# Attention value product moved from split float32r operands to plain fp32 matmuls, one per KV head, with smaller operand buffers

A Trainium2 kernel in raw Bass, reviewed for correctness before it was run.

## The reference

~~~python
import jax
import jax.numpy as jnp
from jax import lax
import numpy as np
D_MODEL = 1024
BATCH = 1
SEQ = 2048
DEPTH = 1
CHUNK = 64
N_META = 16
HEAD_DIM = 64
N_Q_HEADS = 16
N_KV_HEADS = 2
Q_PER_KV = N_Q_HEADS // N_KV_HEADS
ATTN_WIDTH = N_Q_HEADS * HEAD_DIM
KV_WIDTH = N_KV_HEADS * HEAD_DIM
WINDOW = 128
WINDOW_CHUNKS = WINDOW // CHUNK
ROT_DIM = HEAD_DIM // 4
ROPE_THETA = 500000.0
POOL_WINDOWS = (2, 4, 8, 16)
N_POOL_GROUPS = len(POOL_WINDOWS)
POOL_WIDTH = D_MODEL
POOL_GROUP_DIM = POOL_WIDTH // N_POOL_GROUPS
MIX_WIDTH = ATTN_WIDTH + POOL_WIDTH
SPLIT_SIZES = (ATTN_WIDTH, KV_WIDTH, KV_WIDTH, ATTN_WIDTH, POOL_WIDTH, POOL_WIDTH)
IN_WIDTH = sum(SPLIT_SIZES)
SPLIT_POINTS = tuple(int(s) for s in np.cumsum(SPLIT_SIZES)[:-1])
EPS = 1e-6
NEG_INF = -1e30
kernel_name = "hymba_swa_sink_pool_hybrid"
def rms_norm(x, gain):
    xf = x.astype(jnp.float32)
    y = xf * lax.rsqrt(jnp.mean(xf * xf, axis=-1, keepdims=True) + EPS)
    return (y * gain.astype(jnp.float32)).astype(x.dtype)
def partial_rotary(x, pos):
    half = ROT_DIM // 2
    inv_freq = ROPE_THETA ** (-jnp.arange(half, dtype=jnp.float32) * (2.0 / ROT_DIM))
    ang = pos.astype(jnp.float32)[:, None] * inv_freq[None, :]
    cos = jnp.cos(ang)[None, :, None, :]
    sin = jnp.sin(ang)[None, :, None, :]
    xr = x[..., :ROT_DIM].astype(jnp.float32)
    x1, x2 = xr[..., :half], xr[..., half:]
    rot = jnp.concatenate([x1 * cos - x2 * sin, x2 * cos + x1 * sin], axis=-1)
    return jnp.concatenate([rot.astype(x.dtype), x[..., ROT_DIM:]], axis=-1)
def sink_attention(q, k, v, valid, sinks):
    s = jnp.einsum("bnqhgd,bnkhd->bnhgqk", q, k, preferred_element_type=jnp.float32)
    s = s.astype(jnp.float32) * (HEAD_DIM ** -0.5)
    s = jnp.where(valid[None, :, None, None, None, :], s, NEG_INF)
    sink = sinks.astype(jnp.float32).reshape(N_KV_HEADS, Q_PER_KV)[None, None, :, :, None, None]
    m = jnp.maximum(jnp.max(s, axis=-1, keepdims=True), sink)
    p = jnp.exp(s - m)
    denom = jnp.sum(p, axis=-1, keepdims=True) + jnp.exp(sink - m)
    p = (p / denom).astype(v.dtype)
    return jnp.einsum("bnhgqk,bnkhd->bnqhgd", p, v)
def chunked_window_attention(q, k, v, sinks):
    b, L = q.shape[0], q.shape[1]
    n_chunks = (L - N_META) // CHUNK
    q = q.reshape(b, L, N_KV_HEADS, Q_PER_KV, HEAD_DIM)
    q_meta, q_real = q[:, :N_META], q[:, N_META:]
    k_meta, k_real = k[:, :N_META], k[:, N_META:]
    v_meta, v_real = v[:, :N_META], v[:, N_META:]
    o_meta = sink_attention(q_meta[:, None], k_meta[:, None], v_meta[:, None],
                            jnp.ones((1, N_META), dtype=bool), sinks)[:, 0]
    q_c = q_real.reshape(b, n_chunks, CHUNK, N_KV_HEADS, Q_PER_KV, HEAD_DIM)
    k_c = k_real.reshape(b, n_chunks, CHUNK, N_KV_HEADS, HEAD_DIM)
    v_c = v_real.reshape(b, n_chunks, CHUNK, N_KV_HEADS, HEAD_DIM)
    chunk_idx = jnp.arange(n_chunks)
    meta_shape = (b, n_chunks, N_META, N_KV_HEADS, HEAD_DIM)
    k_parts = [jnp.broadcast_to(k_meta[:, None], meta_shape)]
    v_parts = [jnp.broadcast_to(v_meta[:, None], meta_shape)]
    valid_parts = [jnp.ones((n_chunks, N_META), dtype=bool)]
    for shift in range(WINDOW_CHUNKS - 1, -1, -1):
        pad = ((0, 0), (shift, 0), (0, 0), (0, 0), (0, 0))
        k_parts.append(jnp.pad(k_c, pad)[:, :n_chunks])
        v_parts.append(jnp.pad(v_c, pad)[:, :n_chunks])
        valid_parts.append(jnp.broadcast_to((chunk_idx >= shift)[:, None], (n_chunks, CHUNK)))
    k_win = jnp.concatenate(k_parts, axis=2)
    v_win = jnp.concatenate(v_parts, axis=2)
    valid = jnp.concatenate(valid_parts, axis=1)
    o_real = sink_attention(q_c, k_win, v_win, valid, sinks)
    o_real = o_real.reshape(b, n_chunks * CHUNK, N_KV_HEADS, Q_PER_KV, HEAD_DIM)
    o = jnp.concatenate([o_meta, o_real], axis=1)
    return o.reshape(b, L, ATTN_WIDTH)
def multiscale_pool_mixer(u, w_pool, pool_scale):
    b, L = u.shape[0], u.shape[1]
    uf = u.astype(jnp.float32).reshape(b, L, N_POOL_GROUPS, POOL_GROUP_DIM)
    cs = jnp.pad(jnp.cumsum(uf, axis=1), ((0, 0), (1, 0), (0, 0), (0, 0)))
    t = jnp.arange(L)
    means = []
    for g, w in enumerate(POOL_WINDOWS):
        lo = jnp.maximum(t + 1 - w, 0)
        csg = cs[:, :, g]
        win_sum = csg[:, 1:] - csg[:, lo]
        count = (t + 1 - lo).astype(jnp.float32)[None, :, None]
        means.append(win_sum / count)
    pooled = jnp.stack(means, axis=2) - uf
    mixed = jnp.einsum("blgc,gcd->blgd", pooled, w_pool.astype(jnp.float32))
    return (mixed.reshape(b, L, POOL_WIDTH) * pool_scale.astype(jnp.float32)).astype(u.dtype)
def setup_inputs(seed: int = 0) -> dict:
    key = jax.random.key(seed)
    ks = jax.random.split(key, 9)
    f32 = jnp.float32
    x = jax.random.normal(ks[0], (BATCH, SEQ, D_MODEL), f32)
    meta_tokens = jax.random.normal(ks[1], (N_META, D_MODEL), f32)
    norm_gain = 1.0 + 0.02 * jax.random.normal(ks[2], (DEPTH, D_MODEL), f32)
    w_in = jax.random.normal(ks[3], (DEPTH, D_MODEL, IN_WIDTH), f32) * (D_MODEL ** -0.5)
    attn_sinks = jax.random.normal(ks[4], (DEPTH, N_Q_HEADS), f32)
    w_pool = jax.random.normal(ks[5], (DEPTH, N_POOL_GROUPS, POOL_GROUP_DIM, POOL_GROUP_DIM), f32) * (POOL_GROUP_DIM ** -0.5)
    pool_scale = 1.0 + 0.1 * jax.random.normal(ks[6], (DEPTH, POOL_WIDTH), f32)
    w_out = jax.random.normal(ks[7], (DEPTH, MIX_WIDTH, D_MODEL), f32) * (MIX_WIDTH ** -0.5)
    final_norm_gain = 1.0 + 0.02 * jax.random.normal(ks[8], (D_MODEL,), f32)
    return {"x": x, "meta_tokens": meta_tokens, "norm_gain": norm_gain, "w_in": w_in,
            "attn_sinks": attn_sinks, "w_pool": w_pool, "pool_scale": pool_scale,
            "w_out": w_out, "final_norm_gain": final_norm_gain}
def reference(x, meta_tokens, norm_gain, w_in, attn_sinks, w_pool, pool_scale, w_out, final_norm_gain):
    b = x.shape[0]
    meta = jnp.broadcast_to(meta_tokens[None].astype(x.dtype), (b, N_META, D_MODEL))
    h = jnp.concatenate([meta, x], axis=1)
    L = h.shape[1]
    pos = jnp.arange(L, dtype=jnp.int32)
    for layer in range(DEPTH):
        z = rms_norm(h, norm_gain[layer])
        proj = jnp.einsum("bld,de->ble", z, w_in[layer])
        q, k, v, g_attn, u_pool, g_pool = jnp.split(proj, SPLIT_POINTS, axis=-1)
        q = partial_rotary(q.reshape(b, L, N_Q_HEADS, HEAD_DIM), pos)
        k = partial_rotary(k.reshape(b, L, N_KV_HEADS, HEAD_DIM), pos)
        v = v.reshape(b, L, N_KV_HEADS, HEAD_DIM)
        o_attn = chunked_window_attention(q, k, v, attn_sinks[layer])
        o_pool = multiscale_pool_mixer(u_pool, w_pool[layer], pool_scale[layer])
        gated = jnp.concatenate([jax.nn.silu(g_attn) * o_attn, jax.nn.silu(g_pool) * o_pool], axis=-1)
        h = h + jnp.einsum("ble,ed->bld", gated, w_out[layer])
    return rms_norm(h, final_norm_gain)[:, N_META:]
_drawn_inputs = setup_inputs
def setup_inputs(seed=0):
    import zlib
    import numpy as np
    out = dict(_drawn_inputs(seed))
    spreads = {}
    factors = {'meta_tokens': 2.77, 'norm_gain': 5.472, 'attn_sinks': 8.0, 'final_norm_gain': 2.996}
    for name, (base, spread) in spreads.items():
        noise = np.random.default_rng([zlib.crc32(name.encode()), seed]).standard_normal(out[name].shape)
        drawn = base * np.exp(spread * noise) if base else spread * noise
        out[name] = jnp.asarray(drawn.astype(out[name].dtype))
    for name, factor in factors.items():
        out[name] = (out[name] * factor).astype(out[name].dtype)
    return out
~~~

## The kernel before

This version passed the check below.

Parts that the change does not touch are left out, as marked.

~~~python
from contextlib import ExitStack
import numpy as np
import concourse.bass as bass
from concourse import mybir
F32 = mybir.dt.float32
F32R = mybir.dt.float32r
ACT = mybir.ActivationFunctionType
ALU = mybir.AluOpType
AXX = mybir.AxisListType.X
P = 128
D = 1024
KT = D // P
SEQ = 2048
META = 16
CH = 64
HD = 64
HALVES = 2
TOK = SEQ // HALVES
NTT = TOK // P
NCH = TOK // CH
TB = 512
NTB = TOK // TB
HT = 8
PT = 8
NG = 4
KEYS = META + 2 * CH
KPITCH = KEYS + META
META0 = 2 * CH
EPS = 1e-6
SOFTMAX_STEPS = 3
WARM = 36
SCALE = HD ** -0.5
PRE = 32
A_TILES = 2 + 2 * HT
GROUP_BLOCKS = 4
B_BLOCKS = NG * GROUP_BLOCKS
C_STEPS = HT + PT
TG = 2
TPG = NTT // TG
C_BLOCKS = TG * C_STEPS
BLOCKS = A_TILES + B_BLOCKS + C_BLOCKS
USES = A_TILES + B_BLOCKS
FREES = HT + 2 * NG
def build(nc, x, meta, wa, wu, wb, wp, wo, gain_n, gain_f, consts, ident_d, rot, rot_meta, out):
    wc = nc.dram_tensor("wc", (NG, 2, P, KT * P), F32, kind="Internal").ap()
    ctx = ExitStack()
    with ctx:
        base = 16512
        arena = ctx.enter_context(nc.sbuf_tensor("arena", [P, (229344 - base - 64) // 4], F32))
# ... lines 50 to 68 left out
        meta_rows = at(g_at, "meta_rows", [META, D])
        qk, qk_at = place("qk", [P, NCH, 1 + HT, CH])
        gates = at(g_at, "gates_all", [P, HT + PT, TOK])
        wraw, _ = place("wraw", [P, 2, 1024])
        wsplit, _ = place("wsplit", [P, 2, 2, 1024], F32R)
        pooled, pool_at = place("pooled", [P, 2, TOK])
        cursor[0] = pool_at + 16 * TOK
        cos_t = at(pool_at, "cos_t", [P, TOK])
        sin_t = at(pool_at + 4096, "sin_t", [P, TOK])
        gainn = at(pool_at + 8192, "gainn", [P, D])
        swapped = at(pool_at + 12288, "swapped", [P, TOK])
        junk = at(pool_at + 12288, "junk", [P, D])
        probs = at(pool_at + 8192, "probs", [P, 4, 2 * KEYS])
        r_at = cursor[0]
        pth, pth_at = place("pth", [P, 2, TB], F32R)
        ptl, _ = place("ptl", [P, 2, TB], F32R)
        ptm, _ = place("ptm", [P, TB], F32R)
        gsl_first, _ = place("gsl_first", [P, TB], F32R)
        pmeta, _ = place("pmeta", [P, 4, 2, META])
        km, _ = place("km", [P, META])
        kms, _ = place("kms", [P, META])
        vm, _ = place("vm", [P, META])
        vmm, _ = place("vmm", [P, 2 * META])
        mprod, _ = place("mprod", [P, 2 * P])
        assert cursor[0] <= r_at + 4 * 4096
        xr = at(r_at, "xr", [P, 4, D])
        cursor[0] = r_at + 4 * 4096
        ubuf, u_at = place("ubuf", [P, PRE + TOK])
        rotsrc = at(u_at, "rotsrc", [P, TOK])
        gsh = at(u_at, "gsh", [P, 2, TB], F32R)
        wsum, wsum_at = place("wsum", [P, META + TOK])
        gsl = at(wsum_at, "gsl", [P, 2, TB], F32R)
        cph = at(u_at, "cph", [P, 2, 2 * 2 * P], F32R)
        cpl = at(wsum_at, "cpl", [P, 2, 2 * 2 * P], F32R)
        vtok, vtok_at = place("vtok", [P, NTT, P])
        gainf = at(vtok_at, "gainf", [P, D])
        cpraw = at(vtok_at, "cpraw", [P, 2, 2 * 2 * P])
        kw, _ = place("kw", [P, KPITCH])
        warm, _ = place("warm", [P, KPITCH], F32R)
        vh, _ = place("vh", [P, 4, HD], F32R)
        vl, _ = place("vl", [P, 4, HD], F32R)
        vmeta, _ = place("vmeta", [P, P], F32R)
        ident, _ = place("ident", [P, P])
        halo, _ = place("halo", [P, PT, META])
        zm, _ = place("zm", [P, KT, 2, META], F32R)
        cst, _ = place("cst", [P, 32])
        rotm, _ = place("rotm", [P, 2, META])
        stat, _ = place("stat", [P, 72])
        small, _ = place("small", [P, 16])
        assert cursor[0] <= 229344, cursor[0]
        sinks, pscale = cst[:, 10:18], cst[:, 18:26]
        wh, wl = wsplit[:, :, 0, :], wsplit[:, :, 1, :]
        mx, negm, sarg, esink = (stat[:, 8 * i:8 * i + 8] for i in range(4))
# ... lines 122 to 126 left out
        ps = ctx.enter_context(nc.psum_tensor("ps", [P, 8, TB], F32))
        OB, SPARE, PB = 4, 5, (6, 7)
        PTB, PTM = (SPARE, OB), PB[0]
        def sem(name):
            return ctx.enter_context(nc.semaphore(name))
# ... lines 132 to 147 left out
        pb_free = [sem(f"pb_free{i}") for i in range(2)]
        rot_in, rot_sw, rot_sin, rot_cos, rot_done = (sem("rot_" + n) for n in ("in", "sw", "sin", "cos", "done"))
        v_in, v_t, v_tok = sem("v_in"), sem("v_t"), sem("v_tok")
        vmm_r, vm_t, vm_hi, vm_done = sem("vmm_r"), sem("vm_t"), sem("vm_hi"), sem("vm_done")
        m_prod, m_sb, m_done, m_ev = sem("m_prod"), sem("m_sb"), sem("m_done"), sem("m_ev")
        km_sw, km_chain, km_done = sem("km_sw"), sem("km_chain"), sem("km_done")
        tanh_r = sem("tanh_r")
        s_done, s_mask, s_max, s_negm, s_sarg, s_exp = (sem("s_" + n) for n in ("done", "mask", "max", "negm", "sarg", "exp"))
        d_sum, d_rcp, p_ready, t_done = sem("d_sum"), sem("d_rcp"), sem("p_ready"), sem("t_done")
        pt_hi, pt_lo = sem("pt_hi"), sem("pt_lo")
        o_done, o_gate = sem("o_done"), sem("o_gate")
        ks_in = sem("ks_in")
        vw_hi, vw_lo = sem("vw_hi"), sem("vw_lo")
        u_in, u_sum, u_pool, u_halo = (sem("u_" + n) for n in ("in", "sum", "pool", "halo"))
        gs_hi, gs_lo, gs_first = sem("gs_hi"), sem("gs_lo"), sem("gs_first")
        c_done, h_add = sem("c_done"), sem("h_add")
        f_ssq, f_std, f_rstd, f_out = sem("f_ssq"), sem("f_std"), sem("f_rstd"), sem("f_out")
        zero_r = sem("zero_r")
        eps_r = sem("eps_r")
        psc_r = sem("psc_r")
        cu_in = [sem(f"cu_in{i}") for i in range(4)]
        cp_in = [sem(f"cp_in{i}") for i in range(2)]
        cu_hi, cu_lo, cp_hi, cp_lo = sem("cu_hi"), sem("cu_lo"), sem("cp_hi"), sem("cp_lo")
        cm_done, cm_sb = sem("cm_done"), sem("cm_sb")
        wc_out = [sem(f"wc_out{i}") for i in range(2)]
# ... lines 173 to 183 left out
        LAST_BLOCK = BLOCKS * HALVES - 1
        CREDIT = 1
        def score_tile(u, kv):
            return ps[:, 2 * kv + u // 2, u % 2 * KEYS:u % 2 * KEYS + KEYS]
        def settle(eng):
# ... lines 189 to 214 left out
        def _(sp):
            def load(b, slot, src, size=1024, slot_first=False):
                if not slot_first:
                    sp.wait_ge(w_lo, b - 1)
# ... lines 219 to 258 left out
                sp.wait_ge(f_out, NTT * (HALVES - 1) + TPG + t + 1)
                sp.dma_start(out[HALVES - 1, TPG + t], rows[1][:, t, :]).then_inc(out_last, 16)
            sp.wait_ge(out_last, 16 * TPG)
        @block.gpsimd
        def _(pool):
            gp = nc.gpsimd
            gp.memset(warm[:, :].bitcast(F32), 0.0).then_inc(zero_r, 1)
            gp.dma_start(ident[:, :], ident_d).then_inc(ident_in, 16)
            gp.dma_start(cst[:, :], consts).then_inc(const_in, 16)
            gp.dma_start(rotm[:, :, :], rot_meta).then_inc(const_in, 16)
            gp.dma_start(meta_rows[:, :], meta).then_inc(meta_in, 16)
            gp.memset(kw[:, :], 0.0).then_inc(s_done, CREDIT)
            gp.memset(vh[:, :, :].bitcast(F32), 0.0).then_inc(o_gate, CREDIT)
            gp.memset(vl[:, :, :].bitcast(F32), 0.0).then_inc(o_done, CREDIT)
            def load_tables(h):
                gp.dma_start(cos_t[:, :], rot[h, 0]).then_inc(rot_tab, 16)
                gp.dma_start(sin_t[:, :], rot[h, 1]).then_inc(rot_tab, 16)
            def store_rows(h, tg):
                with pool.Fori(0, TPG) as t:
                    pool.wait_ge(f_out, NTT * h + TPG * tg + t + 1)
                    gp.dma_start(out[h, TPG * tg + t], rows[tg][:, t, :]).then_inc(out_done[tg], 16)
            def store_product(g):
                pool.wait_ge(cm_sb, 2 * g + 2)
                for dt in range(2):
                    gp.dma_start(wc[g, dt], cout[:, g % 2, dt, :]).then_inc(wc_out[g % 2], 16)
            def load_rows(h, t):
                pool.wait_ge(z_t, NTT * h + t - 4 + 1)
                gp.dma_start(xr[:, t - 4, :], x[h, t]).then_inc(x_in[t - 4], 16)
            for h in range(HALVES):
                if h == 0:
# ... lines 289 to 301 left out
                def times_cos(r):
                    settle(pool)
                    pool.wait_ge(rot_sw, r + 1)
                    gp.tensor_tensor(rotsrc[:, :], rotsrc[:, :], cos_t[:, :], ALU.mult).then_inc(rot_cos, 1)
                times_cos((1 + HT) * h)
                if h == 0:
                    pool.wait_ge(km_sw, 1)
                    gp.tensor_tensor(km[:, :], km[:, :], rotm[:, 0, :], ALU.mult).then_inc(km_chain, 1)
                    gp.tensor_tensor(kms[:, :], kms[:, :], rotm[:, 1, :], ALU.mult).then_inc(km_chain, 1)
                    pool.wait_ge(km_chain, 2)
                    gp.tensor_tensor(km[:, :], km[:, :], kms[:, :], ALU.add).then_inc(km_chain, 1)
                    pool.wait_ge(km_chain, 3)
                    pool.wait_ge(zero_r, 1)
                    pool.wait_ge(s_done, 1)
                    for end in (slice(0, META), slice(KPITCH - META, KPITCH)):
                        gp.tensor_copy(kw[:, end], km[:, :]).then_inc(km_done, 1)
                    pool.wait_ge(m_ev, 2)
                    for kv in range(2):
# ... lines 320 to 325 left out
                pool.wait_ge(rot_done, (1 + HT) * (h + 1))
                gp.memset(ubuf[:, 0:PRE - META], 0.0).then_inc(u_halo, 1)
                with pool.Fori(0, NCH // 2) as pair:
                    for slot in range(2):
                        n = NCH * h + 2 * pair + slot
                        c = 2 * pair + slot
                        settle(pool)
                        pool.wait_ge(s_done, n + CREDIT)
                        gp.tensor_copy(kw[:, META + CH * slot:META + CH * slot + CH], qk[:, c, 0, :]).then_inc(ks_in, 1)
                pool.wait_ge(s_done, NCH * (h + 1) + CREDIT)
                pool.wait_ge(gs_hi, C_BLOCKS * h + 1)
                gp.tensor_tensor(gsl_first[:, :], gates[:, 0, 0:TB], gsh[:, 0, :].bitcast(F32), ALU.subtract).then_inc(gs_first, 1)
                pool.wait_ge(vw_lo, NCH * (h + 1))
                pool.wait_ge(pb_done[1], USES * (h + 1))
                pool.wait_ge(o_done, NCH * (h + 1) + CREDIT)
                gp.dma_start(gainf[:, :], gain_f).then_inc(gf_in, 16)
                if h + 1 < HALVES:
                    gp.dma_start(gainn[:, :], gain_n).then_inc(gn_in, 16)
                    pool.wait_ge(p_gate, PT * (h + 1))
                    load_tables(h + 1)
                for tg in range(TG):
                    for t in range(TPG):
                        pool.wait_ge(c_used, (TG * h + tg) * (C_STEPS - 1) + 3 * t + 1)
                        gp.dma_start(rows_in[tg][:, t, :], x[h, TPG * tg + t]).then_inc(res_in, 16)
                        if tg == 0 and h + 1 < HALVES:
                            pool.wait_ge(c_used, (TG * h + tg) * (C_STEPS - 1) + 3 * t + 2)
                            gp.dma_start(xr[:, t, :], x[h + 1, t]).then_inc(x_in[t], 16)
                        if tg == 1:
                            pool.wait_ge(f_out, NTT * h + t + 1)
                            gp.dma_start(out[h, t], rows[0][:, t, :]).then_inc(out_done[0], 16)
                pool.wait_ge(c_used, (TG * h + 1) * (C_STEPS - 1) + HT + 1)
                gp.dma_start(gainf1[:, :], gain_f).then_inc(gf_in, 16)
            for tg in range(TG):
                pool.wait_ge(out_done[tg], 16 * TPG * (HALVES - tg))
        @block.scalar
        def _(act):
            sc = nc.scalar
            def split_hi(h, pos, slot, size=1024):
# ... lines 364 to 369 left out
                act.wait_ge(w_in[slot], 8 * (b - slot + 2))
                sc.activation(wh[:, slot, 0:size], wraw[:, slot, 0:size], ACT.Copy).then_inc(w_hi, 1)
            def square(src, junk, acc):
                return sc.activation(junk, src, ACT.Square, scale=1.0 / 32.0, accum_out=acc)
            def z_head(h, t):
# ... lines 375 to 379 left out
                act.wait_ge(z_ssq, NTT * h + t + 1)
                sc.activation(std[:, t % 4:t % 4 + 1], ssq[:, t % 4:t % 4 + 1], ACT.Sqrt, bias=epst).then_inc(z_std, 1)
            def z_tail(h, t):
                act.wait_ge(z_t, NTT * h + t + 1)
                sc.activation(zh[:, t, :, :].rearrange("p k t -> p (k t)"),
                              ps[:, z_bank(h, t):z_bank(h, t) + 2, :].rearrange("p b n -> p (b n)"), ACT.Copy).then_inc(z_hi, 1)
            def final_stats(h, t, spill=junk[:, :]):
                k = NTT * h + t
                act.wait_ge(h_add, k + 1)
                square(rows[t // TPG][:, t % TPG, :], spill, f_ss[:, t % 4:t % 4 + 1]).then_inc(f_ssq, 1)
                act.wait_ge(f_ssq, k + 1)
                sc.activation(f_sd[:, t % 4:t % 4 + 1], f_ss[:, t % 4:t % 4 + 1], ACT.Sqrt, bias=epst).then_inc(f_std, 1)
            def copy_meta(count):
                act.wait_ge(m_prod, count + 1)
                sc.activation(mprod[0:2 * META, :], ps[0:2 * META, SPARE, 0:2 * P], ACT.Copy).then_inc(m_sb, 1)
            def turned_hi(g):
                for ct in range(2):
# ... lines 397 to 399 left out
                    act.wait_ge(cu_in[i % 4], 16 * (i // 4 + 1))
                    sc.activation(cuh[:, i % 4, :], curaw[:, i % 4, :], ACT.Copy).then_inc(cu_hi, 1)
            def copy_product(g, parts=range(2)):
                if g >= 2:
                    act.wait_ge(wc_out[g % 2], 16 * 2 * (g // 2))
                for part in parts:
                    act.wait_ge(cm_done, 2 * g + part + 1)
                    sc.activation(cout[:, g % 2, :, part * TB:part * TB + TB].rearrange("p d (k c) -> p k d c", c=P),
                                  ps[:, 2 * part:2 * part + 2, :].rearrange("p b (j d c) -> p (b j) d c", d=2, c=P),
                                  ACT.Copy).then_inc(cm_sb, 1)
            for h in range(HALVES):
                if h == 0:
# ... lines 412 to 443 left out
                def copy_v(h, tb):
                    act.wait_ge(pb_done[1], use_a(h, 0) + tb + 1)
                    sc.activation(wsum[:, tb * TB:tb * TB + TB], ps[:, PB[1], :], ACT.Copy).then_inc(v_in, 1)
                def copy_k(h, tb):
                    act.wait_ge(pb_done[0], use_a(h, 0) + tb + 1)
                    sc.activation(rotsrc[:, tb * TB:tb * TB + TB], ps[:, (0, PB[0])[tb], :], ACT.Copy).then_inc(rot_in, 1)
                z_head(h, 4)
                z_head(h, 5)
# ... lines 452 to 455 left out
                if h == 0:
                    act.wait_ge(meta_in, 16)
                    square(meta_rows[:, :], junk[0:META, :], f_ss[0:META, 0:1]).then_inc(zm_step, 1)
                    act.wait_ge(zm_step, 1)
                    sc.activation(f_sd[0:META, 0:1], f_ss[0:META, 0:1], ACT.Sqrt, bias=epst[0:META]).then_inc(zm_step, 1)
                if h > 0:
                    act.wait_ge(out_done[0], 16 * TPG * h)
# ... lines 463 to 465 left out
                if h == 0:
                    act.wait_ge(zm_step, 5)
                    sc.activation(zm[:, :, 0, :], ps[:, SPARE, 0:KT * META].rearrange("p (k t) -> p k t", t=META), ACT.Copy).then_inc(zm_step, 1)
                copy_k(h, 1)
                if h == 0:
# ... lines 471 to 479 left out
                act.wait_ge(v_t, h + 1)
                sc.activation(vtok[:, :, :].rearrange("p m f -> p (m f)"), ps[:, 0:2, :].rearrange("p b n -> p (b n)"), ACT.Copy).then_inc(v_tok, 1)
                if h == 0:
                    act.wait_ge(vm_t, 1)
                    sc.activation(vmeta[0:32, :], ps[0:32, SPARE, 0:P], ACT.Copy)
                    sc.activation(vmeta[32:64, :], ps[0:32, SPARE, 0:P], ACT.Copy).then_inc(vm_hi, 1)
                def tanh(use, tb):
                    act.wait_ge(pb_done[tb], use + 1)
                    sc.activation(wsum[:, tb * TB:tb * TB + TB], ps[:, PB[tb], :], ACT.Tanh, scale=0.5).then_inc(tanh_r, 1)
                with act.Fori(0, HT) as j:
                    split_hi(h, 3 + 2 * j, 1)
# ... lines 491 to 507 left out
                def attend_group(g, last):
                    for sub in range(4):
                        n = NCH * h + 4 * g + sub
                        def copy_out(tb):
                            if sub < 2:
                                act.wait_ge(pb_done[tb], use_b(h, g, sub) + 1)
                                if tb == 0:
                                    act.wait_ge(u_halo, (1 + PT) * h + 1 + 2 * g + sub + h)
                                sc.activation(ubuf[:, PRE + tb * TB:PRE + tb * TB + TB], ps[:, PB[tb], :], ACT.Copy).then_inc(u_in, 1)
                            else:
                                if sub == 2 and tb == 0:
                                    act.wait_ge(u_pool, PT * h + 2 * g + 2)
                                tanh(use_b(h, g, sub), tb)
                        copy_out(0)
                        if h == 0 and sub < 2:
                            copy_meta(2 + 2 * g + sub)
                        slot = sub % 2
                        lo_p, hi_p = slot * CH, slot * CH + CH
                        act.wait_ge(o_done, n + CREDIT)
                        sc.activation(vh[lo_p:hi_p, 0:4:3, :], vtok[lo_p:hi_p, 2 * g + sub // 2, :].rearrange("p (k d) -> p k d", k=2),
                                      ACT.Copy).then_inc(vw_hi, 1)
                        if last and sub == 3:
                            act.wait_ge(o_gate, NCH * h + NCH // TG + CREDIT)
                            sc.activation(gsh[:, 0, :], gates[:, 0, 0:TB], ACT.Copy).then_inc(gs_hi, 1)
                        act.wait_ge(t_done, n + 1)
                        for kv in range(2):
                            sc.activation(pth[:, kv, :], ps[:, PTB[kv], :], ACT.Copy).then_inc(pt_hi, 1)
                        for u in range(4):
                            i = sc.activation(ptm[0:32, u * P:u * P + P], ps[32 * u:32 * u + 32, PTM, 0:P], ACT.Copy)
                        i.then_inc(pt_hi, 1)
                        act.wait_ge(pt_hi, 4 * n + 3)
                        sc.activation(ptm[64:96, :], ptm[0:32, :].bitcast(F32), ACT.Copy).then_inc(pt_hi, 1)
                        copy_out(1)
                        if not (last and sub == 3):
                            exponents(n + 1)
                            split_hi(h, A_TILES + GROUP_BLOCKS * g + sub + 2, sub % 2)
                with act.Fori(0, NG - 1) as g:
                    attend_group(g, False)
                attend_group(NG - 1, True)
                def gated_hi(tg, e, slot):
                    slot_free_c(act, h, tg, e)
                    sc.activation(gsh[:, slot, :], gates[:, e, tg * TB:tg * TB + TB], ACT.Copy).then_inc(gs_hi, 1)
                act.wait_ge(o_gate, NCH * (h + 1) + CREDIT)
                act.wait_ge(pb_free[0], FREES * (h + 1) + CREDIT)
                act.wait_ge(pb_free[1], FREES * (h + 1) + CREDIT)
                act.wait_ge(p_gate, PT * (h + 1))
                for tg in range(TG):
# ... lines 555 to 577 left out
        def _(dve):
            ve = nc.vector
            def split_lo(b, slot, size=1024):
                dve.wait_ge(w_hi, b + 1)
                ve.tensor_tensor(wl[:, slot, 0:size], wraw[:, slot, 0:size], wh[:, slot, 0:size].bitcast(F32), ALU.subtract).then_inc(w_lo, 1)
            def hold():
                ve.memset(small[:, 13:14], 0.0)
            for tb in range(NTB):
                ve.memset(small[:, 14 + tb:15 + tb], 0.0).then_inc(pb_free[tb], CREDIT)
            ve.memset(epst, EPS).then_inc(eps_r, 1)
            def z_head(h, t):
# ... lines 589 to 593 left out
            def z_tail(h, t):
                dve.wait_ge(z_hi, NTT * h + t + 1)
                ve.tensor_tensor(zl[:, t, :, :].rearrange("p k t -> p (k t)"),
                                 ps[:, z_bank(h, t):z_bank(h, t) + 2, :].rearrange("p b n -> p (b n)"),
                                 zh[:, t, :, :].rearrange("p k t -> p (k t)").bitcast(F32), ALU.subtract).then_inc(z_lo, 1)
            def final_rows(h, t):
                k = NTT * h + t
# ... lines 601 to 609 left out
            def map_split(g):
# ... lines 611 to 614 left out
                dve.wait_ge(cp_hi, g + 1)
                ve.tensor_tensor(cpl[:, g % 2, :], cpraw[:, g % 2, :], cph[:, g % 2, :].bitcast(F32), ALU.subtract).then_inc(cp_lo, 1)
            def turned_lo(g):
                for ct in range(2):
                    i = 2 * g + ct
                    dve.wait_ge(cu_hi, i + 1)
                    ve.tensor_tensor(cul[:, i % 4, :], curaw[:, i % 4, :], cuh[:, i % 4, :].bitcast(F32), ALU.subtract).then_inc(cu_lo, 1)
            map_split(0)
            turned_lo(0)
# ... lines 624 to 639 left out
            for h in range(HALVES):
# ... lines 641 to 643 left out
                SWAP = [(i + 8) % 16 if i < 16 else i for i in range(32)]
# ... lines 645 to 650 left out
                def rotate(r, dst):
# ... lines 652 to 654 left out
                    ve.tensor_tensor(dst, rotsrc[:, :].rearrange("p (c t) -> p c t", t=CH),
                                     swapped[:, :].rearrange("p (c t) -> p c t", t=CH), ALU.add).then_inc(rot_done, 1)
                def meta_sum(dst, count):
                    dve.wait_ge(m_done, count + 1)
                    ve.tensor_reduce(dst, ps[:, SPARE, 2 * P:2 * P + 2 * META].rearrange("p (l t) -> p t l", l=2), AXX, ALU.add).then_inc(m_ev, 1)
                def silu(dst, use, count, tb):
                    dve.wait_ge(tanh_r, count)
                    ve.scalar_tensor_tensor(dst, wsum[:, tb * TB:tb * TB + TB], 1.0, ps[:, PB[tb], :], ALU.add, ALU.mult).then_inc(pb_free[tb], 1)
                z_head(h, 4)
                z_head(h, 5)
# ... lines 665 to 678 left out
                if h == 0:
                    dve.wait_ge(zm_step, 6)
                    ve.tensor_tensor(zm[:, :, 1, :], ps[:, SPARE, 0:KT * META].rearrange("p (k t) -> p k t", t=META), zm[:, :, 0, :].bitcast(F32), ALU.subtract).then_inc(zm_step, 1)
                split_lo(block_a(h, 2), 0)
                dve.wait_ge(rot_tab, 32 * (h + 1))
# ... lines 684 to 696 left out
                if h == 0:
                    dve.wait_ge(vm_hi, 1)
                    ve.tensor_tensor(vmeta[64:96, :], ps[0:32, SPARE, 0:P], vmeta[0:32, :].bitcast(F32), ALU.subtract).then_inc(vm_done, 1)
                with dve.Fori(0, HT) as j:
                    split_lo(block_a(h, 3 + 2 * j), 1)
# ... lines 702 to 706 left out
                    for tb in range(NTB):
                        silu(gates[:, j, tb * TB:tb * TB + TB], use_a(h, 3 + 2 * j), (2 * HT + 2 * PT) * h + 2 * j + tb + 1, tb)
                def maxima(n, first=False):
                    dve.wait_ge(s_done, n + 1 + CREDIT)
                    if first:
                        for kv in range(2):
# ... lines 713 to 722 left out
                def attend_group(g, last):
                    for sub in range(4):
                        n = NCH * h + 4 * g + sub
                        if sub in (1, 2):
# ... lines 727 to 731 left out
                            ve.tensor_tensor_scan(wsum[:, :], ubuf[:, META:PRE + TOK], ubuf[:, bass.ds(META - (2 << g), META + TOK)], 0.0,
                                                  ALU.add, ALU.subtract).then_inc(u_sum, 1)
                            dve.wait_ge(u_sum, ut + 1)
                            if sub == 1:
                                dve.wait_ge(p_gate, PT * h + 2 * g)
                            ve.scalar_tensor_tensor(pooled[:, sub - 1, :], wsum[:, META:META + TOK], cst[:, bass.ds(2 + g, 1)],
                                                    ubuf[:, PRE:PRE + TOK], ALU.mult, ALU.subtract).then_inc(u_pool, 1)
                            if h == 0:
                                ve.tensor_copy(halo[:, 2 * g + sub - 1, :], ubuf[:, TOK + PRE - META:TOK + PRE]).then_inc(u_halo, 1)
# ... lines 741 to 743 left out
                        for half in range(2):
# ... lines 745 to 748 left out
                            ve.reciprocal(rden[:, heads], dsum[:, heads]).then_inc(d_rcp, 1)
                            dve.wait_ge(d_rcp, 2 * n + half + 1)
                            pr, at_meta = probs[:, :, half * KPITCH:half * KPITCH + 2 * CH], META0 + META * half
                            ve.tensor_tensor(pmeta[:, :, half, :], probs[:, :, at_meta:at_meta + META],
                                             rden[:, heads].unsqueeze(2).to_broadcast([P, 4, META]), ALU.mult)
                            ve.tensor_tensor(pr, pr, rden[:, heads].unsqueeze(2).to_broadcast([P, 4, 2 * CH]), ALU.mult).then_inc(p_ready, 1)
                        def gate_tile(tb):
                            if sub >= 2:
                                silu(gates[:, HT + 2 * g + sub - 2, tb * TB:tb * TB + TB], None,
                                     (2 * HT + 2 * PT) * h + 2 * HT + 2 * (2 * g + sub - 2) + tb + 1, tb)
                        gate_tile(0)
                        split_lo(block_b(h, g, sub + 1), (sub + 1) % 2)
                        slot = sub % 2
                        lo_p, hi_p = slot * CH, slot * CH + CH
                        dve.wait_ge(vw_hi, n + 1)
                        ve.tensor_tensor(vl[lo_p:hi_p, 0:4:3, :], vtok[lo_p:hi_p, 2 * g + sub // 2, :].rearrange("p (k d) -> p k d", k=2),
                                         vh[lo_p:hi_p, 0:4:3, :].bitcast(F32), ALU.subtract).then_inc(vw_lo, 1)
                        if h == 0 and sub < 2:
                            meta_sum(ubuf[:, PRE - META:PRE], 2 + 2 * g + sub)
                        for kv in range(2):
                            dve.wait_ge(pt_hi, 4 * n + kv + 1)
                            ve.tensor_tensor(ptl[:, kv, :], ps[:, PTB[kv], :], pth[:, kv, :].bitcast(F32), ALU.subtract)
                        dve.wait_ge(pt_hi, 4 * n + 4)
                        for u in range(4):
                            i = ve.tensor_tensor(ptm[32:64, u * P:u * P + P], ps[32 * u:32 * u + 32, PTM, 0:P],
                                                 ptm[0:32, u * P:u * P + P].bitcast(F32), ALU.subtract)
                        i.then_inc(pt_lo, 1)
                        if not (last and sub == 3):
                            maxima(n + 1)
                        gate_tile(1)
                        dve.wait_ge(o_done, n + 1 + CREDIT)
                        gslice = gates[:, 0:HT, bass.ds((4 * g + sub) * CH, CH)]
                        ve.scalar_tensor_tensor(gslice, ps[:, OB, :].rearrange("p (j t) -> p j t", t=CH), 0.5, gslice, ALU.mult, ALU.mult).then_inc(o_gate, 1)
                        if sub >= 2:
                            i = 2 * g + sub - 2
                            for tb in range(NTB):
                                dve.wait_ge(pb_free[tb], FREES * h + HT + i + 1 + CREDIT)
                            ve.scalar_tensor_tensor(gates[:, HT + i, :], pooled[:, sub - 2, :], stat[:, bass.ds(56 + i, 1)],
                                                    gates[:, HT + i, :], ALU.mult, ALU.mult).then_inc(p_gate, 1)
# ... lines 788 to 790 left out
                def gated_lo(tg, e, slot):
                    b = C_BLOCKS * h + C_STEPS * tg + e
                    dve.wait_ge(gs_hi, b + 1)
                    ve.tensor_tensor(gsl[:, slot, :], gates[:, e, tg * TB:tg * TB + TB], gsh[:, slot, :].bitcast(F32), ALU.subtract).then_inc(gs_lo, 1)
                def add_rows(tg, t):
                    dve.wait_ge(c_done, NTT * h + tg * TPG + t + 1)
# ... lines 797 to 828 left out
        def _(pe):
# ... lines 830 to 904 left out
            for h in range(HALVES):
# ... lines 906 to 961 left out
                if h == 0:
                    pe.wait_ge(vmm_r, 1)
                    te.transpose(ps[0:32, SPARE, 0:P], vmm[:, :], ident[:, :]).then_inc(vm_t, 1)
                project(0, 1, 0, KT)
                def gate_tile(j):
                    tile_a(3 + 2 * j, 1, lambda tb: pe.wait_ge(rot_in, 2 * ((1 + HT) * h + 1 + j) + tb + 1))
                gate_tile(0)
                with pe.Fori(1, HT) as j:
                    tile_a(2 + 2 * j, 0, lambda tb: pe.wait_ge(pb_free[tb], FREES * h + j + CREDIT))
                    gate_tile(j)
                if h == 0:
# ... lines 973 to 984 left out
                def attend_group(g, last_group):
                    for sub in range(4):
# ... lines 987 to 990 left out
                        def bank_free(tb, ahead=0):
                            if sub in (1, 2) if not ahead else sub < 2:
                                pe.wait_ge(u_in, 2 * (ut - 1 + ahead) + tb + 1)
                            else:
                                pe.wait_ge(pb_free[tb], FREES * h + HT + 2 * g + sub // 3 + (ahead if sub > 1 else 0) + CREDIT)
                        bank_free(0)
                        project(slot, 0, 0, KT)
# ... lines 998 to 1002 left out
                        if h == 0 and sub < 2:
                            turn_meta(2 + 2 * g + sub)
                        def transposes(kv):
                            for u in range(4):
                                last = te.transpose(ps[:, PTB[kv], u * P:u * P + P], probs[:, u, kv * KPITCH:kv * KPITCH + 2 * CH], ident[:, :])
                            return last
                        pe.wait_ge(p_ready, 2 * n + 2)
                        pe.wait_ge(o_gate, n + CREDIT)
                        transposes(1)
                        bank_free(0, ahead=1)
                        te.transpose(ps[:, PTM, 0:P], pmeta[:, :, :, :].rearrange("p u k t -> p (u k t)"), ident[:, :])
                        if h == 0 and sub < 2:
                            pe.wait_ge(m_ev, 2 + 2 * g + sub + 1)
                        transposes(0).then_inc(t_done, 1)
                        if not (last_group and sub == 3):
                            scores(n + 1, 4 * g + sub + 1)
                        project(slot, 1, SOFTMAX_STEPS, KT)
                        pe.wait_ge(pt_lo, n + 1)
                        pe.wait_ge(vw_lo, n + 1)
                        ob = ps[:, OB, :]
                        for kv in range(2):
                            v_h = vh[:, 2 * kv:2 * kv + 2, :].rearrange("p a d -> p (a d)")
                            v_l = vl[:, 2 * kv:2 * kv + 2, :].rearrange("p a d -> p (a d)")
                            te.matmul(ob, v_h, pth[:, kv, :], start=kv == 0, stop=False)
                            te.matmul(ob, v_h, ptl[:, kv, :], start=False, stop=False)
                            te.matmul(ob, v_l, pth[:, kv, :], start=False, stop=False)
                        te.matmul(ob, vmeta[0:96, :], ptm[0:96, :], start=False, stop=True).then_inc(o_done, 1)
                for g in range(NG):
                    attend_group(g, g == NG - 1)
                for tg in range(TG):
                    def step(e, slot, first=False, final=False, ts=range(TPG)):
                        pe.wait_ge(w_lo, block_c(h, tg, e) + 1)
                        if tg == 0 and first:
                            pe.wait_ge(gs_first, h + 1)
                        else:
                            pe.wait_ge(gs_lo, (C_BLOCKS - 1) * h + C_STEPS * tg + e)
                        for t in ts:
                            if first and tg > 0:
                                pe.wait_ge(h_add, NTT * h + (tg - 1) * TPG + t + 1)
                            elif first and t == OB // 2:
                                pe.wait_ge(o_gate, NCH * (h + 1) + CREDIT)
                            elif first and t == PB[0] // 2:
                                for tb in range(NTB):
                                    pe.wait_ge(pb_free[tb], FREES * (h + 1) + CREDIT)
                            low = gsl_first if first and tg == 0 else gsl[:, slot, :]
                            g_h, g_l = gsh[:, slot, t * P:t * P + P], low[:, t * P:t * P + P]
# ... lines 1049 to 1070 left out
_INS = ["x", "meta", "wa", "wu", "wb", "wp", "wo", "gain_n", "gain_f", "consts", "ident", "rot", "rot_meta"]
# ... lines 1072 to 1081 left out
def kernel(x, meta_tokens, norm_gain, w_in, attn_sinks, w_pool, pool_scale, w_out, final_norm_gain):
# ... lines 1083 to 1128 left out
    for name in _INS:
        a = np.ascontiguousarray(arrays[name])
        ins[f"in_{name}"] = a
        args.append(nc.dram_tensor(f"in_{name}", a.shape, mybir.dt.from_np(a.dtype), kind="ExternalInput").ap())
    out = nc.dram_tensor("out_y", (HALVES, NTT, P, D), F32, kind="ExternalOutput").ap()
# ... lines 1134 to 1137 left out
~~~

## The change

The product of probabilities and values used six float32r matmuls per chunk over hi/lo splits, with V zero-padded to 128 columns. The new version keeps one fp32 copy each of the transposed probabilities (`pt`) and of V (`vw`). It issues one fp32 matmul per KV head straight into that head's 64 PSUM partitions, then adds the meta-token product across all 128. This removes three vector subtractions per chunk, one semaphore and several KiB of SBUF per partition, and the start-up memsets that post the semaphore credits move to the new buffers.

~~~diff
--- before.py
+++ after.py
@@ -79,10 +79,9 @@
         swapped = at(pool_at + 12288, "swapped", [P, TOK])
         junk = at(pool_at + 12288, "junk", [P, D])
         probs = at(pool_at + 8192, "probs", [P, 4, 2 * KEYS])
         r_at = cursor[0]
-        pth, pth_at = place("pth", [P, 2, TB], F32R)
-        ptl, _ = place("ptl", [P, 2, TB], F32R)
+        pt, pt_at = place("pt", [P, 2, TB])
         ptm, _ = place("ptm", [P, TB], F32R)
         gsl_first, _ = place("gsl_first", [P, TB], F32R)
         pmeta, _ = place("pmeta", [P, 4, 2, META])
         km, _ = place("km", [P, META])
@@ -104,10 +103,9 @@
         gainf = at(vtok_at, "gainf", [P, D])
         cpraw = at(vtok_at, "cpraw", [P, 2, 2 * 2 * P])
         kw, _ = place("kw", [P, KPITCH])
         warm, _ = place("warm", [P, KPITCH], F32R)
-        vh, _ = place("vh", [P, 4, HD], F32R)
-        vl, _ = place("vl", [P, 4, HD], F32R)
+        vw, _ = place("vw", [P, 2, HD])
         vmeta, _ = place("vmeta", [P, P], F32R)
         ident, _ = place("ident", [P, P])
         halo, _ = place("halo", [P, PT, META])
         zm, _ = place("zm", [P, KT, 2, META], F32R)
@@ -156,9 +154,9 @@
         d_sum, d_rcp, p_ready, t_done = sem("d_sum"), sem("d_rcp"), sem("p_ready"), sem("t_done")
         pt_hi, pt_lo = sem("pt_hi"), sem("pt_lo")
         o_done, o_gate = sem("o_done"), sem("o_gate")
         ks_in = sem("ks_in")
-        vw_hi, vw_lo = sem("vw_hi"), sem("vw_lo")
+        vw_in = sem("vw_in")
         u_in, u_sum, u_pool, u_halo = (sem("u_" + n) for n in ("in", "sum", "pool", "halo"))
         gs_hi, gs_lo, gs_first = sem("gs_hi"), sem("gs_lo"), sem("gs_first")
         c_done, h_add = sem("c_done"), sem("h_add")
         f_ssq, f_std, f_rstd, f_out = sem("f_ssq"), sem("f_std"), sem("f_rstd"), sem("f_out")
@@ -267,10 +265,10 @@
             gp.dma_start(cst[:, :], consts).then_inc(const_in, 16)
             gp.dma_start(rotm[:, :, :], rot_meta).then_inc(const_in, 16)
             gp.dma_start(meta_rows[:, :], meta).then_inc(meta_in, 16)
             gp.memset(kw[:, :], 0.0).then_inc(s_done, CREDIT)
-            gp.memset(vh[:, :, :].bitcast(F32), 0.0).then_inc(o_gate, CREDIT)
-            gp.memset(vl[:, :, :].bitcast(F32), 0.0).then_inc(o_done, CREDIT)
+            gp.memset(vw[:, :, :], 0.0).then_inc(o_gate, CREDIT)
+            gp.memset(pt[:, :, :], 0.0).then_inc(o_done, CREDIT)
             def load_tables(h):
                 gp.dma_start(cos_t[:, :], rot[h, 0]).then_inc(rot_tab, 16)
                 gp.dma_start(sin_t[:, :], rot[h, 1]).then_inc(rot_tab, 16)
             def store_rows(h, tg):
@@ -334,9 +332,9 @@
                         gp.tensor_copy(kw[:, META + CH * slot:META + CH * slot + CH], qk[:, c, 0, :]).then_inc(ks_in, 1)
                 pool.wait_ge(s_done, NCH * (h + 1) + CREDIT)
                 pool.wait_ge(gs_hi, C_BLOCKS * h + 1)
                 gp.tensor_tensor(gsl_first[:, :], gates[:, 0, 0:TB], gsh[:, 0, :].bitcast(F32), ALU.subtract).then_inc(gs_first, 1)
-                pool.wait_ge(vw_lo, NCH * (h + 1))
+                pool.wait_ge(vw_in, NCH * (h + 1))
                 pool.wait_ge(pb_done[1], USES * (h + 1))
                 pool.wait_ge(o_done, NCH * (h + 1) + CREDIT)
                 gp.dma_start(gainf[:, :], gain_f).then_inc(gf_in, 16)
                 if h + 1 < HALVES:
@@ -523,16 +521,16 @@
                             copy_meta(2 + 2 * g + sub)
                         slot = sub % 2
                         lo_p, hi_p = slot * CH, slot * CH + CH
                         act.wait_ge(o_done, n + CREDIT)
-                        sc.activation(vh[lo_p:hi_p, 0:4:3, :], vtok[lo_p:hi_p, 2 * g + sub // 2, :].rearrange("p (k d) -> p k d", k=2),
-                                      ACT.Copy).then_inc(vw_hi, 1)
+                        sc.activation(vw[lo_p:hi_p, :, :], vtok[lo_p:hi_p, 2 * g + sub // 2, :].rearrange("p (k d) -> p k d", k=2),
+                                      ACT.Copy).then_inc(vw_in, 1)
                         if last and sub == 3:
                             act.wait_ge(o_gate, NCH * h + NCH // TG + CREDIT)
                             sc.activation(gsh[:, 0, :], gates[:, 0, 0:TB], ACT.Copy).then_inc(gs_hi, 1)
                         act.wait_ge(t_done, n + 1)
                         for kv in range(2):
-                            sc.activation(pth[:, kv, :], ps[:, PTB[kv], :], ACT.Copy).then_inc(pt_hi, 1)
+                            sc.activation(pt[:, kv, :], ps[:, PTB[kv], :], ACT.Copy).then_inc(pt_hi, 1)
                         for u in range(4):
                             i = sc.activation(ptm[0:32, u * P:u * P + P], ps[32 * u:32 * u + 32, PTM, 0:P], ACT.Copy)
                         i.then_inc(pt_hi, 1)
                         act.wait_ge(pt_hi, 4 * n + 3)
@@ -757,18 +755,10 @@
                                 silu(gates[:, HT + 2 * g + sub - 2, tb * TB:tb * TB + TB], None,
                                      (2 * HT + 2 * PT) * h + 2 * HT + 2 * (2 * g + sub - 2) + tb + 1, tb)
                         gate_tile(0)
                         split_lo(block_b(h, g, sub + 1), (sub + 1) % 2)
-                        slot = sub % 2
-                        lo_p, hi_p = slot * CH, slot * CH + CH
-                        dve.wait_ge(vw_hi, n + 1)
-                        ve.tensor_tensor(vl[lo_p:hi_p, 0:4:3, :], vtok[lo_p:hi_p, 2 * g + sub // 2, :].rearrange("p (k d) -> p k d", k=2),
-                                         vh[lo_p:hi_p, 0:4:3, :].bitcast(F32), ALU.subtract).then_inc(vw_lo, 1)
                         if h == 0 and sub < 2:
                             meta_sum(ubuf[:, PRE - META:PRE], 2 + 2 * g + sub)
-                        for kv in range(2):
-                            dve.wait_ge(pt_hi, 4 * n + kv + 1)
-                            ve.tensor_tensor(ptl[:, kv, :], ps[:, PTB[kv], :], pth[:, kv, :].bitcast(F32), ALU.subtract)
                         dve.wait_ge(pt_hi, 4 * n + 4)
                         for u in range(4):
                             i = ve.tensor_tensor(ptm[32:64, u * P:u * P + P], ps[32 * u:32 * u + 32, PTM, 0:P],
                                                  ptm[0:32, u * P:u * P + P].bitcast(F32), ALU.subtract)
@@ -1017,16 +1007,12 @@
                         if not (last_group and sub == 3):
                             scores(n + 1, 4 * g + sub + 1)
                         project(slot, 1, SOFTMAX_STEPS, KT)
                         pe.wait_ge(pt_lo, n + 1)
-                        pe.wait_ge(vw_lo, n + 1)
+                        pe.wait_ge(vw_in, n + 1)
                         ob = ps[:, OB, :]
                         for kv in range(2):
-                            v_h = vh[:, 2 * kv:2 * kv + 2, :].rearrange("p a d -> p (a d)")
-                            v_l = vl[:, 2 * kv:2 * kv + 2, :].rearrange("p a d -> p (a d)")
-                            te.matmul(ob, v_h, pth[:, kv, :], start=kv == 0, stop=False)
-                            te.matmul(ob, v_h, ptl[:, kv, :], start=False, stop=False)
-                            te.matmul(ob, v_l, pth[:, kv, :], start=False, stop=False)
+                            te.matmul(ps[kv * HD:kv * HD + HD, OB, :], vw[:, kv, :], pt[:, kv, :], start=True, stop=False)
                         te.matmul(ob, vmeta[0:96, :], ptm[0:96, :], start=False, stop=True).then_inc(o_done, 1)
                 for g in range(NG):
                     attend_group(g, g == NG - 1)
                 for tg in range(TG):
~~~

## The check

The check is the build for the chip, then a run in the instruction-level simulator with its race detector on. The run must end, and the outputs must be finite and agree with the reference within bounds. The ways it can end:

A. it passes
B. a data race: two accesses to the same memory (SBUF, PSUM or DRAM) that nothing orders, a PSUM bank conflict among them
C. a semaphore race: a wait that different increments can meet, or an increment or clear that is not ordered with a wait and can change what the wait sees
D. deadlock or hang: instructions wait on each other for ever, whether the build finds the cycle, the simulator stops, or the run times out
E. NaN or inf turns up in an output or on the way
F. wrong values: finite, but they differ from the reference by more than the check allows
G. a read of memory that was never written or still holds another tile's data, or an access out of bounds
H. the build refuses the kernel: no space, an operand or instruction that the hardware rules do not allow, or a check of the builder such as low-precision accumulation
I. the chip stops the program with an error

## The review, before the run

**Start-up memset of `pt` (least trusted).**
- The credit for `o_done` used to come from a memset of `vl`, which lay in the persistent area beside `kw`. It now comes from `gp.memset(pt[:, :, :], 0.0).then_inc(o_done, CREDIT)`.
- `pt` is the first thing placed after `r_at = cursor[0]`, and `xr = at(r_at, "xr", [P, 4, D])` starts at the same byte. `pt` spans 2·512·4 = 4096 bytes per partition, which is exactly `xr[:, 0, :]`.
- `xr` holds the input rows of phase A, so slot 0 must receive `x[0, 0]` at the start of the kernel. `load_rows` serves only the later tiles, through `xr[:, t - 4, :]` after a wait on `z_t`. The first four loads are in parts not shown.
- The loader waiting for `o_done >= 1` would give an order. Every `o_done` wait shown belongs to phase B or later: `act.wait_ge(o_done, n + CREDIT)`, `dve.wait_ge(o_done, n + 1 + CREDIT)`, and Pool's wait at the end of the half.
- A load issued from another queue is unordered with the memset. A load issued from Pool has only program order. The kernel does not rely on that elsewhere: Pool waits on `s_done` before rewriting the `kw` it cleared itself.
- The memset also follows several DMA issues and three other memsets, so it may land on rows already loaded. The old kernel never cleared `pth`; its first write came in phase B.

**`pt` in steady state: safe.** ACT writes it after `o_done >= n+1`, so the previous chunk's matmuls have finished. PE reads it after `pt_lo >= n+1`. DVE posts that after `pt_hi >= 4n+4`, which needs all four ACT increments of the chunk, both `pt` copies included.

**`vw`: safe.** ACT waits for the credit of the later Pool memset, the same arrangement as `vh`/`vl`. PE waits on `o_gate` (the `vw` memset) and on `vw_in >= n+1`. Rows 64:128 are zero at n=0, so no unwritten bytes are read. There are 16 increments per half, matching `NCH * (h + 1)` before the `gainf` load over `vtok`.

**Removed DVE waits: safe.** `pt_hi >= 4n+4` already follows ACT's `vw` copy of that chunk. The removed DVE reads of banks 4 and 5 only shorten their occupancy. ACT's reads still precede PE's next writes through `pt_lo`.

**OB bank: safe.** The Trainium skill's PSUM page gives the region cleared by a starting matmul as the bank times the 32-partition quadrants written. The two `start=True` matmuls cover quadrants 0–1 and 2–3, so neither clears the other. The closing 128-row meta matmul finds every bit set and adds. Output starts of 0 and 64 are legal column positions.

**Shapes and dtypes: safe.** The stationary operand is [128, 64], the moving one [128, 512], the output [64, 512], one bank, all fp32. The `ptm`/`vmeta` operands remain float32r. Precision does not fall.

**Moved aliases: probably safe.**
- `gsl_first` shifts from offset 10240 to 6144, that is from `xr` slot 2 to slot 1. Slot 1 is reloaded after `c_used >= 5` in the half, later than the first step that reads it, if `c_used` counts steps in order.
- `pmeta`, `km`, `vmm` and `mprod` shift from slot 3 to slot 2. Tile 6 leaves slot 2 before tile 7 leaves slot 3, so the order that protected them still holds.

**Old names.** A leftover `pth_at` or `vw_lo` in an unseen line would stop the build, but nothing shown uses one.

Chances: A 6%, B 83%, C 1%, D 1%, E 1%, F 3%, G 1%, H 3%, I 1%.

Forecast: B.

## The result

The version failed with a data race.

~~~text
RaceCondition: Single-core race (core 0)
WRITE(xr_81) without proper synchronization with prior op WRITE(pt_72) which is Pool instruction #12, but this WRITE is only synchronized with Pool instructions through #4. The current op is SDMA packets on HWDGE queue of SP (qSPDynamicHW) engines 0,1,2,3,4,5,6,7,8,9,10,11,12,13,14,15 (#6 on engine 0).
Prior Instruction I-381 :  PL Memset out=[dt.float32@pt_72_set:[[1024, 128], [1, 1024]]] mode=Const constant=0  update:S[o_done]++1
Current Instruction I-112 :  SP DMACopy out=[dt.float32@xr_81_set:[[4096, 128], [1, 1024]]] in=[dt.float32@in_x_set:[[1024, 128], [1, 1024]]] queue=qSPDynamicHW mode=Copy oob_is_err=True cce_op=AluOpType.bypass single_packet=False ant_dge_precooked=True  update:S[x_first0]+=16
~~~

## The repair

A later version passed the same check. Against the failing version:

~~~diff
--- before.py
+++ after.py
@@ -260,20 +260,20 @@
         @block.gpsimd
         def _(pool):
             gp = nc.gpsimd
             gp.memset(warm[:, :].bitcast(F32), 0.0).then_inc(zero_r, 1)
             gp.dma_start(ident[:, :], ident_d).then_inc(ident_in, 16)
             gp.dma_start(cst[:, :], consts).then_inc(const_in, 16)
             gp.dma_start(rotm[:, :, :], rot_meta).then_inc(const_in, 16)
             gp.dma_start(meta_rows[:, :], meta).then_inc(meta_in, 16)
             gp.memset(kw[:, :], 0.0).then_inc(s_done, CREDIT)
-            gp.memset(vw[:, :, :], 0.0).then_inc(o_gate, CREDIT)
-            gp.memset(pt[:, :, :], 0.0).then_inc(o_done, CREDIT)
+            gp.memset(vw[:, 0, :], 0.0).then_inc(o_gate, CREDIT)
+            gp.memset(vw[:, 1, :], 0.0).then_inc(o_done, CREDIT)
             def load_tables(h):
                 gp.dma_start(cos_t[:, :], rot[h, 0]).then_inc(rot_tab, 16)
                 gp.dma_start(sin_t[:, :], rot[h, 1]).then_inc(rot_tab, 16)
             def store_rows(h, tg):
                 with pool.Fori(0, TPG) as t:
                     pool.wait_ge(f_out, NTT * h + TPG * tg + t + 1)
                     gp.dma_start(out[h, TPG * tg + t], rows[tg][:, t, :]).then_inc(out_done[tg], 16)
             def store_product(g):
                 pool.wait_ge(cm_sb, 2 * g + 2)
~~~

## Why

**The fault.** Two start-up writes share the same bytes, and nothing orders them.

- `pt` is the first buffer placed after `r_at = cursor[0]`, and `xr = at(r_at, "xr", [P, 4, D])` begins at the same mark. `pt` is 2·512 = 1024 fp32 words per partition, 4096 bytes, which is the size of one `xr` slot.
- The change made Pool clear it at start-up: `gp.memset(pt[:, :, :], 0.0).then_inc(o_done, CREDIT)`.
- The first rows of `x` are loaded into `xr` at start-up too. The load is in lines left out. The message gives its queue (`qSPDynamicHW`), its shape (128 rows of 1024 words at the `xr` row pitch of 4096 words) and its semaphore, `x_first0`. The shape is that of one slot, and the name and the overlap with `pt` point to slot 0; the message prints no offset.

**How the message comes about.** The memset is Pool instruction #12. It announces its end only through `S[o_done]++1`. The DMA is ordered only after Pool instructions through #4, so the clear is not among the work it has waited for. In this simulation the memset is the prior operation and the DMA the current one. Nothing in the program forces that order. Pool reaches the memset after other memsets and DMA issues, while SP issues its load without waiting for that memset.

**Why the version before passed.** Its `o_done` credit came from a memset of `vl`, which was placed in the later area beside `kw`, away from `xr`. `pth` already lay over `xr` slot 0, but its only write shown is the ACT copy in `attend_group`, after `act.wait_ge(t_done, n + 1)`. The overlay is therefore old. What was new is a write to that region at start-up.

**The repair.** It replaces the two memsets with `gp.memset(vw[:, 0, :], 0.0).then_inc(o_gate, CREDIT)` and `gp.memset(vw[:, 1, :], 0.0).then_inc(o_done, CREDIT)`.

- The second line removes the fault: Pool no longer writes `pt`, so SP's load has no partner.
- The first line shrinks the old clear to one half, so that the two memsets together still clear all of `vw` and each posts one credit. Both semaphores start at the same count as before.
- This is a cure and not only a silenced check, because `pt` needs no clear. In each chunk ACT fills both halves with `sc.activation(pt[:, kv, :], ps[:, PTB[kv], :], ACT.Copy)`, and PE reads them only after `pe.wait_ge(pt_lo, n + 1)`. The clear of `vw` is needed: at n = 0 ACT writes partitions 0 to 63 only, and the matmul reads all 128.

**What has nothing to do with it.** The plain fp32 matmuls into 64 partitions, the renamed `vw_in`, the removed DVE subtractions and the moved `gsl_first`, `pmeta` and `km` all stay in the version that passed.

**What is not settled.** The text of SP's first loads and their waits is left out. The failing version stopped at the race, so its output values were not compared. Whether a wait on `o_done` before the load would also have passed was not run.

## On a chip

It can do harm on a chip: if Pool's clear lands after SP's load and before the norm has read those rows, rows of the first tile become zero, and the output is wrong without an error; in the order the simulator took, the load would overwrite the zeros. This rests on the overlay in the code, on the tool message, and on the Trainium skill's page "Trainium Architecture — The Big Picture", which says engines run in parallel and that unsynchronised access to the same memory is a real hazard. It was not run on a chip.

## The review in hindsight

The review was right, in cause and in letter. The deciding step was to compute addresses instead of trusting names: `pt` "spans 2·512·4 = 4096 bytes per partition, which is exactly `xr[:, 0, :]`". It then asked which wait could order the new clear before the first load, listed the `o_done` waits shown, and found them all in phase B or later.

The review left open which queue issues that load and said that one from another queue would be unordered. The message shows SP's queue, so that branch held. It also noted that the old kernel never cleared `pth`, which separates the new early write from the long-standing overlay.

It feared that the memset would land on rows already loaded. The tool saw the other order, memset first and DMA second. Both are the same unordered pair, so this is no flaw.

The places it closed as safe or probably safe (`pt` in steady state, `vw`, the OB bank, the shapes and dtypes, the removed DVE waits, the moved aliases) all remain in the version that passed; only the start-up clear of `vw` was split in two.

## What to carry to other kernels

When a memset that posts a semaphore credit is moved to another buffer, treat it as a new write at that moment, and look up every other tensor placed over the same bytes. A buffer that shares memory with an earlier phase may be safe for its normal writes and still be unsafe for a clear at start-up. Check whether the clear is needed at all: if every element is written before it is read, the credit can move to the clear of another buffer. Then check that buffer's overlays in the same way, and check that each reader or writer of a cleared buffer is still ordered after its clear.
